# A change to a kernel

A Trainium2 kernel in raw Bass. Each change is traced through the code before it is run; then its result is given, and at the end why.

## The inputs

From the reference program:

~~~python
D_MODEL = 1024
BATCH = 1
SEQ = 512
DEPTH = 1
D_MIX = D_MODEL
N_GROUPS = 4
GROUP = D_MIX // N_GROUPS
HEAD_DIM = 64
LRU_BLOCKS = GROUP // HEAD_DIM
LRU_BLOCK_DIM = GROUP // LRU_BLOCKS
LRU_CONV = 4
LRU_C = 8.0
SC_CONV = 3
FOX_HEADS = GROUP // HEAD_DIM
NSA_HEADS = GROUP // HEAD_DIM
CMP_LEN = 32
CMP_STRIDE = 16
CMP_HIDDEN = 128
SLC_BLOCK = 64
SLC_TOPK = 16
WINDOW = 512
Q_BLOCK = 128
REL_BUCKETS = 32
REL_MAX_DIST = 128
D_FF = ((8 * D_MODEL // 3 + 255) // 256) * 256
NEG_INF = -1e30
BIG = 1e30
RMS_EPS = 1e-6
C_LRU_X = 0
C_LRU_G = C_LRU_X + GROUP
C_SC_B = C_LRU_G + GROUP
C_SC_C = C_SC_B + GROUP
C_SC_X = C_SC_C + GROUP
C_FOX_Q = C_SC_X + GROUP
C_FOX_K = C_FOX_Q + GROUP
C_FOX_V = C_FOX_K + GROUP
C_FOX_F = C_FOX_V + GROUP
C_NSA_Q = C_FOX_F + FOX_HEADS
C_NSA_KV = C_NSA_Q + GROUP
C_NSA_G = C_NSA_KV + 6 * HEAD_DIM
N_IN = C_NSA_G + 3 * NSA_HEADS
DEPTH_2 = 4
N_MIXERS = 3
GRID_W = 64
EPS = 1e-6
CONV_WIDTH = 31
NAT_HEADS = 16
NAT_MAX_KH = 8
NAT_KW = 16
def setup_inputs(seed=0):
    out = dict(first_inputs(seed))
    for name, value in second_inputs(seed + 1).items():
        if name != "x":
            out[name + "_2"] = value
    return out
def setup_inputs(seed=0):
    import zlib
    import numpy as np
    out = dict(_drawn_inputs(seed))
    spreads = {}
    factors = {'lru_b_gates': 8.0,
     'fox_f_bias': 27.944,
     'fox_qk_norm': 4.907,
     'nsa_qk_norm': 5.835,
     'nsa_gate_bias': 8.0,
     'norm_ffn': 3.622,
     'norm1_g_2': 2.846,
     'conv_b_in_2': 3.824,
     'conv_ln_g_2': 3.867,
     'conv_ln_b_2': 3.996,
     'nat_q_norm_g_2': 8.0,
     'nat_k_norm_g_2': 8.0,
     'nat_rpb_2': 50.414,
     'ret_gn_g_2': 26.617,
     'norm2_g_2': 5.169,
     'conv_dw_b_2': 3.264,
     'ffn_dw_b_2': 5.319}
    for name, (base, spread) in spreads.items():
        noise = np.random.default_rng([zlib.crc32(name.encode()), seed]).standard_normal(out[name].shape)
        drawn = base * np.exp(spread * noise) if base else spread * noise
        out[name] = __import__('jax').numpy.asarray(drawn.astype(out[name].dtype))
    for name, factor in factors.items():
        out[name] = (out[name] * factor).astype(out[name].dtype)
    return out
~~~

## The kernel

This version passes the check below. Parts that the changes do not touch are left out, as marked.

~~~python
import itertools
import math
from collections import deque
from contextlib import ExitStack
import numpy as np
import concourse.bass as bass
from concourse import mybir
T = 512
D = 1024
DC = 8
FFC = 22
EPS = 1e-6
NEG = -1.0e30
ML = 896
# ... lines 15 to 19 left out
NKEY = 256
NAT_KEYS = (0, 64, 192, 256)
# ... lines 22 to 35 left out
    out, at = {}, 0
# ... lines 37 to 70 left out
    def __init__(self, aps, free=()):
        self.spare = deque((ap, free) for ap in aps)
    def get(self):
        return Slot(self, *self.spare.popleft())
class Slot:
    def __init__(self, ring, ap, free):
        self.ring, self.ap, self.free = ring, ap, free
    def done(self, *events):
        self.ring.spare.append((self.ap, events))
# ... lines 80 to 82 left out
    def wait_ge(self, sem, value):
        if self.passed.get(id(sem), 0) < value:
            self.passed[id(sem)] = value
            self.e.wait_ge(sem, value)
class Count:
    def wait_ge(self, *a):
        return self
    def then_inc(self, *a):
        return self
# ... lines 92 to 96 left out
def build(nc, wst, xin, prm, cst, gatew, cmpw1, cmpw2, relm, natb, rope, dist, out):
# ... lines 98 to 101 left out
    MUL, ADD, SUB, MAX, MIN = ALU.mult, ALU.add, ALU.subtract, ALU.max, ALU.min
    AX = mybir.AxisListType.X
    with ExitStack() as ctx:
        def sb(name, shape, dt=f32):
# ... lines 106 to 116 left out
        PT = sb("PT", [128, 2, 4, T])
        BI = sb("BI", [128, 4, ML])
# ... lines 119 to 129 left out
        PSB = [ctx.enter_context(nc.psum_tensor(f"PS{i}", [128, T], f32)) for i in range(8)]
# ... lines 131 to 136 left out
        dve_made, act_made, pool_made, pe_made = sem("dve_made"), sem("act_made"), sem("pool_made"), sem("pe_made")
        out_stored = sem("out_stored")
        counted, value = {}, {}
        def did(s, *events, by=1):
            n = counted.get(id(s), 0) + by
            counted[id(s)] = n
            for event in events:
                value[event] = (s, n)
            return s, by
        def at(event):
            return value.get(event, (None, 0)) if counted["dry"] else value[event]
# ... lines 148 to 163 left out
        def half(ap, p):
            return ap[64 * p:64 * p + 64, :]
# ... lines 166 to 171 left out
        def walk(steps):
            ids = itertools.count()
            def step(name, *args):
                i = next(ids)
                if name in steps:
                    steps[name](i, *args)
                return i
            tiles = Ring([TT[:, i, :] for i in range(NTILE)])
            pads = Ring([PD[:, i, :] for i in range(NPAD)])
            banks = Ring([p[:, :] for p in PSB])
# ... lines 182 to 185 left out
            def small(n=1):
                if state["small"] + n > 128:
                    state["small"] = 0
                a = state["small"]
                state["small"] += n
                return SM[:, a:a + n]
# ... lines 192 to 224 left out
            def later(fn, delay=3, first=False):
                due = state["tile"] + delay
                if not first:
                    bg.append((due, fn))
                    return
                n = len(soon)
                while n and soon[n - 1][0] > due:
                    n -= 1
                soon.insert(n, (due, fn))
# ... lines 234 to 364 left out
            def attend(units, every, beside={}):
                flight = {}
# ... lines 367 to 369 left out
                def scores(n):
                    x = units[n]
                    W = x["W"]
                    pair = banks.get(), banks.get()
                    ss = [rows.get() for _ in range(1 if 2 * W <= T else 2)]
                    sp = [ss[0].ap[:, W * p:W * p + W] if len(ss) == 1 else ss[p].ap[:, 0:W] for p in range(2)]
                    mx, nm, sm, rc = small(2), small(2), small(2), small(2)
                    i = step("pair_scores", x["q"], x["k"], tuple(y[0] for y in x["made"]), x["u"], W, x["extra"],
                             [y.ap for y in pair], [y for z in pair for y in z.free], sp, [y for z in ss for y in z.free],
                             x["bias"], x["bias_made"], mx, nm, sm)
                    for p in range(2):
                        pair[p].done((i, "max", p))
                    st["max"] = (i, "max", 1)
                    flight[n] = (ss, sp, sm, rc, (i, "exp", 1))
                def normalise(n):
                    ss, sp, sm, rc, made = flight[n]
                    i = step("pair_normalise", sp, sm, rc, made, units[n]["gate"](), units[n]["gate_made"]())
                    flight[n] = (ss, sp, (i, "p"))
                def turn(n):
                    ss, sp, made = flight[n]
                    W = units[n]["W"]
                    bks = [banks.get() for _ in ss]
                    slots = [rows.get() for _ in ss]
                    one = len(ss) == 1
                    tp, pp = ([y[0].ap[:, W * p:W * p + W] if one else y[p].ap[:, 0:W] for p in range(2)]
                              for y in (bks, slots))
                    parts = [(slots[m].ap[:, 0:2 * W if one else W], bks[m].ap[:, 0:2 * W if one else W])
                             for m in range(len(ss))]
                    i = step("pair_turn", sp, W // 128, made, tp, [y.free for y in bks], parts,
                             [y for z in slots for y in z.free])
                    for y in ss:
                        y.done((i, "tr", 1))
                    for m, y in enumerate(bks):
                        y.done((i, "pt", m))
                    flight[n] = (slots, pp, (i, "pt", len(ss) - 1))
                def values(n):
                    x = units[n]
                    slots, pp, made = flight.pop(n)
                    ob, ob_free = x["ob"]()
                    i = step("pair_values", ob, x["u"], [x["v"](j) for j in range(x["W"] // 128)], pp, x["start"],
                             x["stop"], (made, *(y[0] for y in x["v_made"]), *ob_free))
                    for y in slots:
                        y.done((i, "pv"))
                    if x["after"] is not None:
                        x["after"]((i, "pv"))
                def beat(n):
                    def f():
                        if 0 <= n - 3 < len(units):
                            values(n - 3)
                        if 0 <= n - 2 < len(units):
                            turn(n - 2)
                        if 0 <= n - 1 < len(units):
                            normalise(n - 1)
                        if n < len(units):
                            scores(n)
                        if n in beside:
                            beside[n]()
                    return f
# ... lines 428 to 525 left out
            def fg(c, bank, made):
# ... lines 527 to 539 left out
                i0 = step("forget_exp", y.ap[c4], w_.ap[c4], u.ap[c4], e_.ap[c4], (sg, "sig"), free)
# ... lines 541 to 560 left out
            def fox(j, bank, made):
# ... lines 562 to 569 left out
                q, qt = st["fox", 0]
                k, kt = st["fox", 1]
                ob = []
# ... lines 573 to 586 left out
                attend([dict(q=q.ap, k=[k.ap, k.ap], made=(qt, kt), u=u, W=128 * (u + 1), extra=(extra, cum_made),
                             bias=[causal(mask, u)] * 2, bias_made=("cst2",), gate=lambda: None, gate_made=lambda: (),
# ... lines 589 to 658 left out
            def nsa_q(c, bank, made):
                b = tiles.get()
                z = scaled(b.ap, bank, n_mix, made, b.free)
                qt = head_norm(b, z, G8[:, 1:2])
                vt, vtok = st["nv"]
                ob = []
                heads = []
                cmp = {}
                def cmp_scores():
                    sc, b0, b1 = tiles.get(), banks.get(), banks.get()
                    mx, sm, rc = small(8), small(8), small(8)
# ... lines 670 to 674 left out
                def cmp_soft():
                    sc, sm, rc, made = cmp["a"]
                    i = step("cmp_soft", c, sc.ap, sm, rc, made, st["gt"])
                    cmp["a"] = (sc, (i, "p"))
                def cmp_turn():
                    sc, made = cmp["a"]
                    bks, pcs = [], []
# ... lines 682 to 700 left out
                kb, other, kt, swapped = st["nk"]
# ... lines 702 to 707 left out
                for u in (3, 2, 1, 0):
                    for br in range(2):
                        units.append(dict(
                            q=b.ap, k=[kb.ap, other.ap] if br == 0 else [other.ap, kb.ap], made=(qt, kt, swapped), u=u,
                            W=128 * (u + 1), extra=None, bias=[causal(BI[:, 2 * c + p, :], u) for p in range(2)],
# ... lines 713 to 716 left out
                            ob=out, start=(u, br) == (3, 0), stop=False, after=after if (u, br) == (0, 1) else None))
# ... lines 718 to 734 left out
            def ffn(norm, nxt, layer, final=False):
                hid = {}
                cur = {}
                def pair(m, b, made):
# ... lines 739 to 792 left out
            def conv_layer(norm, nxt, ci, bias_free):
# ... lines 794 to 902 left out
                for _ in range(2):
                    y = banks.get()
# ... lines 905 to 907 left out
                for k, (o, _) in enumerate(outs):
# ... lines 909 to 917 left out
                banks.spare.extend(ys.spare)
                linear(mv, 8, residual(nxt), wide=True)
                return tuple(x for _, free in stage.spare for x in free)
            def nat_layer(norm, nxt, bias_free):
                mv = [None] * 8
                cur = {}
                slot_free = [bias_free] * 4
                turned = Ring([PT[:, i, j, :] for i in range(2) for j in range(4)], (*pt_free[0], *pt_free[1]))
                def evac(m, bank, made):
# ... lines 927 to 932 left out
                    if kind == 0:
                        for h in (2 * c, 2 * c + 1):
                            fetch(BI[:, h % 4, 0:3 * NKEY], natb[h, :, :], bias_in[h % 4], ("nat_in", h),
                                  *slot_free[h % 4])
                    if kind < 2:
                        cur[kind] = (b, head_norm(b, z, G8[:, 2:3] if kind == 0 else pcol("nat_k")))
                        return
                    v0, v1 = tiles.get(), tiles.get()
                    toks = []
                    def tokens(src, n, dst):
                        bank = banks.get()
                        i = step("to_tokens", src, n, z, dst.ap, dst.free, bank.ap, bank.free)
                        bank.done((i, "tok"))
                        toks.append((i, "tok"))
                        return i
                    def go():
                        tokens(b.ap, 4, v0)
                        b.done((tokens(b.ap[:, 64:448], 3, v1), "tr"))
                    later(go, first=True)
# ... lines 952 to 989 stand in the diff
                        for x in (q, k, v0, v1):
                            x.done((i, "pv"))
                        pt_free[0] = pt_free[1] = ((i, "pv"),)
                        y = tiles.get()
                        i = step("copy_out", y.ap.rearrange("p (r c) -> p r c", c=64),
                                 ob.ap.rearrange("p (c r) -> p r c", r=8), ((i, "pv"), *y.free))
                        ob.done((i, "y"))
# ... lines 997 to 1013 stand in the diff
                st["lg"] = (i, "lg")
                linear(mv, 8, residual(nxt), wide=True, late=7)
                return (st["max"],)
            def ret_layer(norm, nxt, bias_free):
                fetch(cosv, rope[0, :, :], bias_in[1], "cos", *bias_free)
                fetch(sinv, rope[1, :, :], bias_in[2], "sin", *bias_free)
                fetch(dv, dist, bias_in[3], "dist", *bias_free)
                mvs = [None] * 8
                dm_free = [bias_free]
                rt = G8[:, 4:8]
                def start():
                    norm_stats(norm)
                    st["rope"] = step("rope_scale", norm["rs"].ap, norm["rs_made"])
                    def turn():
                        bank = banks.get()
                        i = step("rs_tokens", norm["rs"].ap, norm["rs_made"], rt, bank.ap, bank.free)
                        bank.done((i, "rt"))
                        norm["z"] = (i, "tr")
                        st["rt"] = (i, "rt")
                    later(turn, 8)
                def head(h):
                    qk, vts, gs, cur = {}, [], [], {}
                    pt = h % 2
# ... lines 1037 to 1039 left out
                    later(decay, 20)
                    def rotate(m, bank, made):
# ... lines 1042 to 1049 left out
                        c, i0 = cur["c"]
                        x1 = qk[m - 1][0]
                        i = step("rotate_2", bank.ap, x.ap, a.ap, x1.ap, c.ap, (*x.free, *a.free), made, i0)
# ... lines 1053 to 1056 left out
                    def scores(j):
                        def f():
                            bank = banks.get()
                            i = step("ret_scores", j, [qk[n][0].ap for n in range(4)], (qk[1][1], qk[3][1]), bank.ap,
                                     bank.free, pt, (st["dm"], *pt_free[pt]))
                            bank.done((i, "p"))
                            if j == 3:
                                cur["p"] = (i, "p")
                                dm_free[0] = (cur["p"],)
                                for n in range(4):
                                    qk[n][0].done((i, "mm"))
                        return f
# ... lines 1069 to 1073 left out
                    def values(u):
                        bank = banks.get()
                        i = step("ret_values", u, [v.ap for v, _ in vts], (cur["p"], vts[3][1]), pt, bank.ap, bank.free,
                                 small(6), cur["mv"][:, 2 * u:2 * u + 2], cur["rs"][:, u:u + 1])
                        cur["o", u] = (bank, (i, "rs"))
                        if u == 3:
                            pt_free[pt] = ((i, "mm"),)
                            for v, _ in vts:
                                v.done((i, "mm"))
# ... lines 1083 to 1089 left out
                    def beat(u):
                        def f():
                            if u == 0:
                                cur["mv"], cur["rs"] = small(8), small(4)
                            if u < 4:
                                values(u)
                            if u > 0:
                                centre(u - 1)
                        return f
# ... lines 1099 to 1147 left out
        def tensor(e):
            w = Waits(e)
            def mac(i, o, after, first, last, b, j, h, l, events):
# ... lines 1151 to 1157 left out
                if events:
                    t.then_inc(*did(pe_made, *events))
            def mac_tokens(i, o, after, first, last, b, j, t, h, l, events):
# ... lines 1161 to 1168 left out
                if events:
                    t.then_inc(*did(pe_made, *events))
            def rsqrt(i, rs, rs_free, acc, made, mat, n, bank, bank_free):
                for event in bank_free:
# ... lines 1173 to 1175 left out
                e.matmul(bank, mat, acc, start=True, stop=True).then_inc(*did(pe_made, (i, "mm")))
            def turn4(src, bank, n, event):
                for b in range(n):
                    t = e.transpose(bank[:, 128 * b:128 * b + 128], src[:, 128 * b:128 * b + 128], ident)
                t.then_inc(*did(pe_made, event))
            def to_tokens(i, src, n, made, dst, dst_free, bank, bank_free):
                for event in bank_free:
# ... lines 1183 to 1185 left out
                turn4(src, bank, n, (i, "tr"))
            def pair_scores(i, q, k, made, u, W, extra, pair, pair_free, sp, s_free, bias, bias_made, mx, nm, sm):
                for event in (*pair_free, *made):
                    w.wait_ge(*at(event))
                for p in range(2):
                    t = e.matmul(pair[p][:, 0:W], half(q, p)[:, 128 * u:128 * u + 128], half(k[p], p)[:, 0:W],
                                 start=True, stop=extra is None)
                    if extra is None:
                        t.then_inc(*did(pe_made, (i, "sc", p)))
                if extra is not None:
                    pick, cum_made = extra
                    w.wait_ge(*at(cum_made))
                    for p, (sel, cum) in enumerate(pick):
                        e.matmul(pair[p][:, 0:W], sel, cum[:, 0:W], start=False, stop=True).then_inc(
                            *did(pe_made, (i, "sc", p)))
            def pair_turn(i, sp, n, made, tp, bank_free, parts, slot_free):
                for event in bank_free[0]:
                    w.wait_ge(*at(event))
                w.wait_ge(*at(made))
                for p in range(2):
                    if p and len(parts) == 2:
                        for event in bank_free[1]:
                            w.wait_ge(*at(event))
                    for j in range(n):
                        t = e.transpose(tp[p][:, 128 * j:128 * j + 128], sp[p][:, 128 * j:128 * j + 128], ident)
                    t.then_inc(*did(pe_made, (i, "tr", p)))
            def pair_values(i, o, u, v, pp, start, stop, after):
                for event in after:
                    w.wait_ge(*at(event))
                for j in range(len(v)):
                    for p in range(2):
# ... lines 1217 to 1241 stand in the diff
                w.wait_ge(*at("gw"))
                for event in (*b0_free, *b1_free):
                    w.wait_ge(*at(event))
                e.matmul(b0, GW[:, 128 * c:128 * c + 128], xc, start=True, stop=True).then_inc(
                    *did(pe_made, (i, "m0")))
                e.matmul(b1, GW[:, 256 + 128 * c:384 + 128 * c], xc, start=True, stop=True).then_inc(
                    *did(pe_made, (i, "m1")))
            def gates(i, g, made, bank, bank_free):
                for event in bank_free:
                    w.wait_ge(*at(event))
                w.wait_ge(*at(made))
                turn4(g, bank, 4, (i, "tr"))
            def cmp_product(i, l0, bk, bk_free, blk, made):
# ... lines 1255 to 1262 left out
                t.then_inc(*did(pe_made, (i, "mm")))
            def cmp_kv(i, hid, made, b0, b0_free, ht, ht_free, b1, b1_free, b2, b2_free, sq, sq_free):
# ... lines 1265 to 1267 left out
                e.transpose(b0[:, 0:64], hid[0:64, 0:128], ident[0:64, 0:64]).then_inc(*did(pe_made, (i, "tr")))
# ... lines 1269 to 1272 left out
                e.matmul(b1[:, 0:31], W2[:, 0:128], ht[:, 0:31], start=True, stop=True).then_inc(
                    *did(pe_made, (i, "mk")))
                e.matmul(b2[0:31, 0:64], ht[:, 32:63], W2[:, 128:192], start=True, stop=True).then_inc(
                    *did(pe_made, (i, "mv")))
            def cmp_norm(i, sq, made, bk, bk_free, r, r_free):
# ... lines 1278 to 1280 left out
                e.matmul(bk[:, 0:31], bones, sq[:, 0:31], start=True, stop=True).then_inc(*did(pe_made, (i, "mm")))
            def cmp_scores(i, c, q, made, sc, sc_free, b0, b0_free, b1, b1_free, mx):
                for event in (*made, *b0_free, *b1_free):
                    w.wait_ge(*at(event))
                for p, bk in enumerate((b0, b1)):
                    for u in range(4):
                        t = e.matmul(bk[:, 32 * u:32 * u + 31], half(q, p)[:, 128 * u:128 * u + 128],
                                     half(KC, p)[:, 0:31], start=True, stop=True)
                    t.then_inc(*did(pe_made, (i, "m", p)))
            def cmp_turn(i, sc, made, bks, pcs):
                pr = by31(sc[:, 0:256], 8)
                for p, (bk, bk_free) in enumerate(bks):
# ... lines 1293 to 1297 left out
                    t.then_inc(*did(pe_made, (i, "tr") if p else (i, "tr", 0)))
            def cmp_values(i, o, pc, after):
                for event in after:
                    w.wait_ge(*at(event))
                e.matmul(o, VC[0:31, 0:64], pc[0:31, 0:T], start=False, stop=True).then_inc(*did(pe_made, (i, "mm")))
            def pe_taps(i, dgs, dg_made, pad, u_made, bk, bk_free, event):
# ... lines 1304 to 1309 left out
                t.then_inc(*did(pe_made, event))
            def add_up(i, k, d, d_free, o, o_made):
# ... lines 1312 to 1315 left out
                e.matmul(d, ones, o, start=k == 0, stop=k == 7).then_inc(*did(pe_made, (i, "mm")))
# ... lines 1317 to 1327 left out
            def ret_values(i, u, v, made, pt, bank, bank_free, s6, mv, rs):
# ... lines 1329 to 1332 left out
                t.then_inc(*did(pe_made, (i, "mm")))
            def ret_out(i, c, os, made, bank, bank_free, g, g_made, gain):
# ... lines 1335 to 1339 left out
                t.then_inc(*did(pe_made, (i, "tr")))
            walk(dict(
                mac=mac, mac_tokens=mac_tokens, rs_tokens=rs_tokens, rsqrt=rsqrt, to_tokens=to_tokens, pair_scores=pair_scores, pair_turn=pair_turn,
                pair_values=pair_values, lru_gates=lru_gates,
                nat_scores=nat_scores, nat_turn=nat_turn, nat_values=nat_values, gates=gates, cmp_product=cmp_product, cmp_kv=cmp_kv, cmp_norm=cmp_norm, cmp_scores=cmp_scores,
                cmp_turn=cmp_turn, cmp_values=cmp_values, pe_taps=pe_taps, add_up=add_up, ret_scores=ret_scores,
                ret_values=ret_values, ret_out=ret_out))
        def scalar(e):
            w = Waits(e)
            table = [None]
# ... lines 1350 to 1354 left out
            def split_block(i, b):
# ... lines 1356 to 1358 left out
                e.activation(WH[:, b % NSPLIT, :], RAW[:, b % NRAW, :], ACT.Copy).then_inc(*did(hi_made, ("hi", b)))
            def split_to(i, k, src, made):
                w.wait_ge(*at(made))
                e.activation(HH[:, k, :], src, ACT.Copy).then_inc(*did(act_made, (i, "hi")))
            def norm_chunk(i, k, gain, x_made, first, s, s_free, sq, total):
# ... lines 1364 to 1366 left out
                if first:
                    e.activation(XH[:, k, :], x, ACT.Copy, scale=gain).then_inc(*did(act_made, (i, "hi")))
                for event in s_free:
                    w.wait_ge(*at(event))
                e.activation(s, x, ACT.Square).then_inc(*did(act_made, (i, "sq")))
            def rsqrt(i, rs, rs_free, acc, made, mat, n, bank, bank_free):
# ... lines 1373 to 1377 left out
                e.activation(rs, bank, ACT.Ln, scale=1.0 / n, bias=eps).then_inc(*did(act_made, (i, "ln")))
                w.wait_ge(*at((i, "ln")))
                e.activation(rs, rs, ACT.Exp, scale=-0.5).then_inc(*did(act_made, (i, "rs")))
# ... lines 1381 to 1384 left out
            def two_squares(i, acc, acc_free, s, s_free, a, b, made):
# ... lines 1386 to 1389 left out
                for event in s_free:
# ... lines 1391 to 1393 left out
            def to_tokens(i, src, n, made, dst, dst_free, bank, bank_free):
                for event in dst_free:
                    w.wait_ge(*at(event))
                w.wait_ge(*at((i, "tr")))
                e.activation(dst[:, 0:128 * n], bank[:, 0:128 * n], ACT.Copy).then_inc(*did(act_made, (i, "tok")))
            def pair_scores(i, q, k, made, u, W, extra, pair, pair_free, sp, s_free, bias, bias_made, mx, nm, sm):
                ln_exp()
                w.wait_ge(*at((i, "neg")))
                for p in range(2):
                    e.activation(sp[p], sp[p], ACT.Exp, scale=1.0, bias=nm[:, p:p + 1],
                                 accum_out=sm[:, p:p + 1]).then_inc(*did(act_made, (i, "exp", p)))
            def pair_turn(i, sp, n, made, tp, bank_free, parts, slot_free):
                for event in slot_free:
                    w.wait_ge(*at(event))
# ... lines 1408 to 1425 stand in the diff
                    w.wait_ge(*at(event))
                e.activation(o, src, ACT.Sigmoid, scale=1.0, bias=bias).then_inc(*did(act_made, (i, "sig")))
            def gelu(i, b, made):
                table[0] = ACT.Gelu_apprx_tanh
                w.wait_ge(*at(made))
                e.activation(b, b, ACT.Gelu_apprx_tanh).then_inc(*did(act_made, (i, "f")))
            def gelu_from(i, b, b_free, bank, made):
                table[0] = ACT.Gelu_apprx_tanh
                for event in b_free:
                    w.wait_ge(*at(event))
                w.wait_ge(*at(made))
                e.activation(b, bank, ACT.Gelu_apprx_tanh).then_inc(*did(act_made, (i, "f")))
            def taps(i, o, free, bank, src, made, name, c, nch, n, bias):
                w.wait_ge(*at(made))
                e.activation(bank, src[:, n - 1:n - 1 + T], ACT.Identity, scale=pcol(name, (n - 1) * nch + c),
                             bias=bias).then_inc(*did(act_made, (i, n - 1)))
            def ffn_taps(i, bank, pad, made, layer, ch):
                w.wait_ge(*at(made))
                e.activation(bank, pad[:, 1:513], ACT.Identity, scale=pcol("ffn_dw_w", 132 * layer + 44 + ch),
                             bias=pcol("ffn_dw_b", 44 * layer + ch)).then_inc(*did(act_made, (i, "c")))
            def silu(i, b, made):
                table[0] = ACT.Silu
                w.wait_ge(*at(made))
                e.activation(b, b, ACT.Silu).then_inc(*did(act_made, (i, "f")))
            def decay_gains(i):
                ln_exp()
                w.wait_ge(*at("lru_abs"))
                e.activation(c_e, c_ab, ACT.Exp, scale=-1.0).then_inc(*did(act_made, "lru_e"))
                w.wait_ge(*at("lru_u"))
                e.activation(c_l, c_u, ACT.Ln).then_inc(*did(act_made, "lru_ln"))
            def lru_gates(i, c, xc, made, r, r_free, g, g_free, th, th_free, b0, b0_free, b1, b1_free):
                table[0] = ACT.Tanh
# ... lines 1458 to 1460 left out
                e.activation(r, b0, ACT.Sigmoid, bias=pcol("lru_b", c)).then_inc(*did(act_made, (i, "r")))
# ... lines 1462 to 1464 left out
                e.activation(g, b1, ACT.Sigmoid, bias=pcol("lru_b", 2 + c)).then_inc(*did(act_made, (i, "i")))
# ... lines 1466 to 1469 left out
                e.activation(th, r, ACT.Tanh, scale=c_NL[:, c:c + 1]).then_inc(*did(act_made, (i, "th")))
            def lru_roots(i, c, xc, r, g, th, made):
                ln_exp()
                e.activation(r, r, ACT.Exp, scale=c_L[:, c:c + 1]).then_inc(*did(act_made, (i, "a")))
                w.wait_ge(*at((i, "max")))
                e.activation(xc, xc, ACT.Ln).then_inc(*did(act_made, (i, "l1")))
                e.activation(th, th, ACT.Ln, scale=2.0).then_inc(*did(act_made, (i, "l2")))
            def lru_scan(i, xc, r, g, th, j):
                ln_exp()
                w.wait_ge(*at((i, "less")))
                e.activation(th, th, ACT.Exp, scale=0.5).then_inc(*did(act_made, (i, "root")))
            def forget_exp(i, y, w_, u, e_, made, free):
                ln_exp()
                w.wait_ge(*at((i, "abs")))
                e.activation(e_, u, ACT.Exp, scale=-1.0).then_inc(*did(act_made, (i, "e")))
# ... lines 1485 to 1499 left out
            def cmp_norm(i, sq, made, bk, bk_free, r, r_free):
# ... lines 1501 to 1504 left out
                e.activation(r[:, 0:31], bk[:, 0:31], ACT.Ln, scale=1.0 / 64, bias=eps).then_inc(
                    *did(act_made, (i, "ln")))
                w.wait_ge(*at((i, "ln")))
                e.activation(r[:, 0:31], r[:, 0:31], ACT.Exp, scale=-0.5).then_inc(*did(act_made, (i, "rs")))
            def cmp_scores(i, c, q, made, sc, sc_free, b0, b0_free, b1, b1_free, mx):
# ... lines 1510 to 1512 left out
                e.activation(pr, pr, ACT.Exp).then_inc(*did(act_made, (i, "exp")))
# ... lines 1514 to 1532 left out
            def ln_rsqrt(i, var, made):
# ... lines 1534 to 1537 left out
                e.activation(var, var, ACT.Exp, scale=-0.5).then_inc(*did(act_made, (i, "rs")))
            def ln_out(i, k, o, made, y, y_free, gain, bias):
# ... lines 1540 to 1543 left out
                e.activation(y, o, ACT.Silu, scale=gain, bias=bias).then_inc(*did(act_made, (i, "silu")))
                w.wait_ge(*at((i, "silu")))
                e.activation(HH[:, k, :], y, ACT.Copy).then_inc(*did(act_made, (i, "hi")))
            def ret_gains(i, e_, u, l, w_, lg, nl):
                ln_exp()
                e.activation(e_, dec, ACT.Exp, scale=-math.log(2.0)).then_inc(*did(act_made, (i, "e")))
                w.wait_ge(*at((i, "u")))
                e.activation(l, u, ACT.Ln).then_inc(*did(act_made, (i, "l")))
            def decay(i, nl, lg, lg_made, free):
                ln_exp()
                w.wait_ge(*at((i, "min")))
                e.activation(dm, dm, ACT.Exp).then_inc(*did(act_made, (i, "dm")))
            def to_values(i, v, bank, rt, after):
                for event in after:
                    w.wait_ge(*at(event))
                e.activation(v, bank, ACT.Copy, scale=rt).then_inc(*did(act_made, (i, "v")))
            def ret_values(i, u, v, made, pt, bank, bank_free, s6, mv, rs):
                ln_exp()
                w.wait_ge(*at((i, "stats")))
                e.activation(rs, mv[:, 1:2], ACT.Ln, scale=1.0, bias=eps).then_inc(*did(act_made, (i, "ln")))
                w.wait_ge(*at((i, "ln")))
                e.activation(rs, rs, ACT.Exp, scale=-0.5).then_inc(*did(act_made, (i, "rs")))
# ... lines 1566 to 1573 left out
        def vector(e):
# ... lines 1575 to 1585 left out
            def norm_chunk(i, k, gain, x_made, first, s, s_free, sq, total):
# ... lines 1587 to 1594 left out
                if k and not (first and k % 2):
                    w.wait_ge(*at((i, "sq")))
                    w.wait_ge(*at(total))
                    e.tensor_tensor(sq, sq, s, ADD).then_inc(*did(dve_made, (i, "sum")))
            def add_x(i, m, bank, made):
                for event in made:
                    w.wait_ge(*at(event))
                e.tensor_tensor(X[:, m, :], bank, X[:, m, :], ADD).then_inc(*did(dve_made, (i, "x")))
# ... lines 1603 to 1609 left out
            def pair_scores(i, q, k, made, u, W, extra, pair, pair_free, sp, s_free, bias, bias_made, mx, nm, sm):
                for event in (*s_free, *bias_made):
                    w.wait_ge(*at(event))
                for p in range(2):
                    w.wait_ge(*at((i, "sc", p)))
                    e.tensor_tensor_reduce(out=sp[p], in0=pair[p][:, 0:W], in1=bias[p], scale=1.0, scalar=-3.0e38,
                                           op0=ADD, op1=MAX, accum_out=mx[:, p:p + 1]).then_inc(
                        *did(dve_made, (i, "max", p)))
                w.wait_ge(*at((i, "max", 1)))
                e.tensor_scalar(nm, mx, -1.0, None, MUL).then_inc(*did(dve_made, (i, "neg")))
            def pair_normalise(i, sp, sm, rc, made, gate, gate_made):
                w.wait_ge(*at(made))
                e.reciprocal(rc, sm).then_inc(*did(dve_made, (i, "rc")))
                for event in gate_made:
                    w.wait_ge(*at(event))
                w.wait_ge(*at((i, "rc")))
                for p in range(2):
                    if gate is None:
                        t = e.tensor_scalar(sp[p], sp[p], rc[:, p:p + 1], None, MUL)
# ... lines 1629 to 1653 stand in the diff
            def taps(i, o, free, bank, src, made, name, c, nch, n, bias):
                for event in free:
                    w.wait_ge(*at(event))
                for j in range(n - 2, -1, -1):
                    w.wait_ge(*at((i, j + 1)))
                    e.scalar_tensor_tensor(bank if j else o, src[:, j:j + T], pcol(name, j * nch + c), bank, MUL,
                                           ADD).then_inc(*did(dve_made, (i, j), *(() if j else ((i, "taps"),))))
            def times_bank(i, o, bank, b, after):
                for event in after:
                    w.wait_ge(*at(event))
                e.tensor_tensor(o, bank, b, MUL).then_inc(*did(dve_made, (i, "m")))
            def times(i, o, b, o_made, b_made):
                w.wait_ge(*at(o_made))
                w.wait_ge(*at(b_made))
                e.tensor_tensor(o, o, b, MUL).then_inc(*did(dve_made, (i, "m")))
            def decay_gains(i):
                w.wait_ge(*at("prm"))
                e.scalar_tensor_tensor(c_ab, lam, -1.0, lam, MUL, MAX).then_inc(*did(dve_made, "lru_abs"))
                w.wait_ge(*at("lru_e"))
                e.tensor_scalar(c_u, c_e, 1.0, 1.0, MUL, ADD).then_inc(*did(dve_made, "lru_u"))
                w.wait_ge(*at("lru_u"))
                e.tensor_scalar(c_w, c_u, 1.0, 1e-30, SUB, ADD).then_inc(*did(dve_made, "lru_w"))
# ... lines 1676 to 1678 left out
                e.tensor_scalar(c_l, c_l, 1e-30, None, ADD).then_inc(*did(dve_made, "lru_l"))
# ... lines 1680 to 1685 left out
                e.tensor_scalar(c_u, lam, -1.0, 0.0, MUL, MAX).then_inc(*did(dve_made, "lru_pos"))
                w.wait_ge(*at("lru_pos"))
                e.tensor_tensor(c_L, c_L, c_u, ADD).then_inc(*did(dve_made, "lru_soft"))
# ... lines 1689 to 1692 left out
            def lru_roots(i, c, xc, r, g, th, made):
# ... lines 1694 to 1697 left out
                e.tensor_scalar(xc, th, 1.0, None, ADD).then_inc(*did(dve_made, (i, "one")))
                e.tensor_scalar(th, th, 1e-30, None, MAX).then_inc(*did(dve_made, (i, "max")))
            def lru_scan(i, xc, r, g, th, j):
# ... lines 1701 to 1705 left out
                e.tensor_tensor_scan(xc, r, g, 0.0, MUL, ADD).then_inc(*did(dve_made, (i, "h")))
            def gates(i, g, made, bank, bank_free):
                w.wait_ge(*at((i, "tr")))
# ... lines 1709 to 1714 left out
            def forget_exp(i, y, w_, u, e_, made, free):
# ... lines 1716 to 1718 left out
                e.tensor_scalar(y, y, PRM[c4, POFF["fg_bias"]:POFF["fg_bias"] + 1], None, ADD).then_inc(
# ... lines 1720 to 1722 left out
                e.scalar_tensor_tensor(u, y, -1.0, y, MUL, MAX).then_inc(*did(dve_made, (i, "abs")))
            def forget_log(i, u, e_, l, wt, i0):
                w.wait_ge(*at((i0, "e")))
                e.tensor_scalar(u, e_, 1.0, 1.0, MUL, ADD).then_inc(*did(dve_made, (i, "u")))
                w.wait_ge(*at((i, "u")))
                e.tensor_scalar(wt, u, 1.0, 1e-30, SUB, ADD).then_inc(*did(dve_made, (i, "w")))
                w.wait_ge(*at((i, "w")))
                e.reciprocal(wt, wt).then_inc(*did(dve_made, (i, "wr")))
            def forget_sum(i, l, wt, u, e_, w_, cbuf, free, j):
                w.wait_ge(*at((j, "l")))
                e.tensor_scalar(l, l, 1e-30, None, ADD).then_inc(*did(dve_made, (i, "l")))
# ... lines 1734 to 1744 left out
                e.tensor_tensor_scan(cbuf, u, w_, 0.0, MUL, ADD).then_inc(*did(dve_made, (i, "cum")))
# ... lines 1746 to 1844 left out
                e.tensor_tensor(o, two, po, ADD).then_inc(*did(dve_made, (i, "half")))
# ... lines 1846 to 2019 left out
def kernel(**inp):
# ... lines 2021 to 2044 left out
    W = {"w_in": np.concatenate(parts, axis=1), "w_out": np.concatenate([g["w_out"][0][128 * k:128 * k + 128] for k in OUT_ORDER])}
# ... lines 2046 to 2075 left out
    at = 0
# ... lines 2077 to 2133 left out
    row, col = np.arange(128) % 8, np.arange(128) // 8
# ... lines 2135 to 2154 left out
~~~

## The check

Each version is built for the chip and then run in the instruction-level simulator with its race detector on. The run must end, and the outputs must be finite and agree with the reference within bounds. A version can fail by a data race, a semaphore race, a deadlock, NaN or inf, wrong values, a read of memory that it has not written, or a refusal by the build. The simulator fills memory that was never written with NaN and refuses most reads of bytes that still belong to an earlier tile.

## Change 1, to the kernel above

~~~diff
--- before.py
+++ after.py
@@ -952,38 +952,45 @@
                     (q, qt), (k, kt) = cur[0], cur[1]
                     flight = {}
                     blocks = [(v0, 0), (v0, 1)], [(v1, 0), (v1, 1)], [(v1, 1), (v1, 2)], [(v0, 2), (v0, 3)]
-                    def scores(u):
+                    def scores(n):
+                        us = (2 * n, 2 * n + 1)
                         pair = banks.get(), banks.get()
-                        s = tiles.get()
-                        mx, nm, sm, rc = small(2), small(2), small(2), small(2)
-                        table = (0, 1, 1, 2)[u]
-                        bias = [BI[:, (2 * c + p) % 4, NKEY * table:NKEY * table + NKEY] for p in range(2)]
-                        i = step("nat_scores", q.ap, k.ap, (qt[0], kt[0]), u, [x.ap for x in pair],
-                                 [y for x in pair for y in x.free], s.ap, s.free, bias, 2 * c, mx, nm, sm)
+                        ss = tiles.get(), tiles.get()
+                        mx, nm, sm, rc = small(4), small(4), small(4), small(4)
+                        bias = [[BI[:, (2 * c + p) % 4, NKEY * x:NKEY * x + NKEY] for p in range(2)]
+                                for x in ((0, 1), (1, 2))[n]]
+                        i = step("nat_scores", q.ap, k.ap, (qt[0], kt[0]), us, [x.ap for x in pair],
+                                 [y for x in pair for y in x.free], [s.ap for s in ss], [y for s in ss for y in s.free],
+                                 bias, 2 * c, mx, nm, sm)
                         for p in range(2):
-                            pair[p].done((i, "max", p))
-                        st["max"] = (i, "max", 1)
-                        flight[u] = (s, sm, rc, (i, "exp", 1))
-                    def normalise(u):
-                        s, sm, rc, made = flight[u]
-                        i = step("nat_normalise", s.ap, sm, rc, made)
-                        flight[u] = (s, (i, "p"))
-                    def turn(u):
-                        s, made = flight[u]
-                        bank, slot = banks.get(), turned.get()
-                        i = step("nat_turn", s.ap, made, slot.ap, slot.free, bank.ap, bank.free)
-                        s.done((i, "tr"))
-                        bank.done((i, "pt"))
-                        flight[u] = (slot, (i, "pt"))
-                    def values(u):
-                        if u == 0:
+                            pair[p].done((i, "max", 1, p))
+                        st["max"] = (i, "max", 1, 1)
+                        flight[n] = (ss, sm, rc, (i, "exp"))
+                    def normalise(n):
+                        ss, sm, rc, made = flight[n]
+                        i = step("nat_normalise", [s.ap for s in ss], sm, rc, made)
+                        flight[n] = (ss, i)
+                    def turn(n):
+                        ss, i0 = flight[n]
+                        bks, slots = (banks.get(), banks.get()), (turned.get(), turned.get())
+                        i = step("nat_turn", [s.ap for s in ss], i0, [x.ap for x in slots],
+                                 [y for x in slots for y in x.free], [x.ap for x in bks], [y for x in bks for y in x.free])
+                        for m in range(2):
+                            ss[m].done((i, "tr", m))
+                            bks[m].done((i, "pt", m))
+                        flight[n] = (slots, i)
+                    def values(n):
+                        if n == 0:
                             cur["ob"] = banks.get()
-                        slot, made = flight.pop(u)
+                        slots, i0 = flight.pop(n)
                         ob = cur["ob"]
-                        v = [[x.ap[:, 128 * n + 64 * p:128 * n + 64 * p + 64] for x, n in blocks[u]] for p in range(2)]
-                        i = step("nat_values", ob.ap, u, v, slot.ap, (made, *toks, *(ob.free if u == 0 else ())))
-                        slot.done((i, "pv"))
-                        if u < 3:
+                        v = [[[x.ap[:, 128 * y + 64 * p:128 * y + 64 * p + 64] for x, y in blocks[u]] for p in range(2)]
+                             for u in (2 * n, 2 * n + 1)]
+                        i = step("nat_values", ob.ap, 2 * n, v, [x.ap for x in slots], i0,
+                                 (*toks, *(ob.free if n == 0 else ())))
+                        for m in range(2):
+                            slots[m].done((i, "pv"))
+                        if n == 0:
                             return
                         for h in (2 * c, 2 * c + 1):
                             slot_free[h % 4] = (st["max"],)
@@ -997,17 +1004,17 @@
                         mv[c] = split_to(c, y.ap, (i, "y"), y)
                     def beat(n):
                         def f():
-                            if n < 4:
+                            if 0 <= n - 3 < 2:
+                                values(n - 3)
+                            if 0 <= n - 2 < 2:
+                                turn(n - 2)
+                            if 0 <= n - 1 < 2:
+                                normalise(n - 1)
+                            if n < 2:
                                 scores(n)
-                            if 0 <= n - 1 < 4:
-                                normalise(n - 1)
-                            if 0 <= n - 2 < 4:
-                                turn(n - 2)
-                            if 0 <= n - 3 < 4:
-                                values(n - 3)
                         return f
-                    for n in range(7):
-                        later(beat(n), 4 + 3 * n)
+                    for n in range(5):
+                        later(beat(n), 4 + 4 * n)
                 linear(norm["mv"], 24, evac, mid=lambda: norm_stats(norm), pace=1)
                 norm_end(norm)
                 i = step("ret_gains", *(small(8) for _ in range(6)))
@@ -1217,25 +1224,30 @@
                         t = e.matmul(half(o, p)[:, 128 * u:128 * u + 128], v[j][p], pp[p][:, 128 * j:128 * j + 128],
                                      start=start and j == 0, stop=stop and j == len(v) - 1)
                 t.then_inc(*did(pe_made, (i, "pv")))
-            def nat_scores(i, q, k, qk_made, u, pair, pair_free, s, s_free, bias, h, mx, nm, sm):
+            def nat_scores(i, q, k, qk_made, us, pair, pair_free, ss, s_free, bias, h, mx, nm, sm):
                 for event in (*pair_free, *qk_made):
                     w.wait_ge(*at(event))
-                a = NAT_KEYS[u]
-                for p in range(2):
-                    e.matmul(pair[p][:, 0:NKEY], half(q, p)[:, 128 * u:128 * u + 128], half(k, p)[:, a:a + NKEY],
-                             start=True, stop=True).then_inc(*did(pe_made, (i, "sc", p)))
-            def nat_turn(i, s, made, slot, slot_free, bank, bank_free):
+                for n, u in enumerate(us):
+                    a = NAT_KEYS[u]
+                    for p in range(2):
+                        e.matmul(pair[p][:, NKEY * n:NKEY * n + NKEY], half(q, p)[:, 128 * u:128 * u + 128],
+                                 half(k, p)[:, a:a + NKEY], start=True, stop=True).then_inc(*did(pe_made, (i, "sc", n, p)))
+            def nat_turn(i, ss, i0, slots, slot_free, bks, bank_free):
                 for event in bank_free:
                     w.wait_ge(*at(event))
-                w.wait_ge(*at(made))
-                turn4(s, bank, 4, (i, "tr"))
-            def nat_values(i, o, u, v, slot, after):
+                for n in range(2):
+                    w.wait_ge(*at((i0, "p", n)))
+                    turn4(ss[n], bks[n], 4, (i, "tr", n))
+            def nat_values(i, o, u0, v, slots, i0, after):
                 for event in after:
                     w.wait_ge(*at(event))
-                for j in range(2):
-                    for p in range(2):
-                        t = e.matmul(half(o, p)[:, 128 * u:128 * u + 128], v[p][j],
-                                     slot[:, 256 * p + 128 * j:256 * p + 128 * j + 128], start=j == 0, stop=j == 1)
+                for n in range(2):
+                    u = u0 + n
+                    w.wait_ge(*at((i0, "pt", n)))
+                    for j in range(2):
+                        for p in range(2):
+                            t = e.matmul(half(o, p)[:, 128 * u:128 * u + 128], v[n][p][j],
+                                         slots[n][:, 256 * p + 128 * j:256 * p + 128 * j + 128], start=j == 0, stop=j == 1)
                 t.then_inc(*did(pe_made, (i, "pv")))
             def lru_gates(i, c, xc, made, r, r_free, g, g_free, th, th_free, b0, b0_free, b1, b1_free):
                 w.wait_ge(*at(made))
@@ -1408,18 +1420,20 @@
                 for m, (slot, bank) in enumerate(parts):
                     w.wait_ge(*at((i, "tr", m if len(parts) == 2 else 1)))
                     e.activation(slot, bank, ACT.Copy).then_inc(*did(act_made, (i, "pt", m)))
-            def nat_scores(i, q, k, qk_made, u, pair, pair_free, s, s_free, bias, h, mx, nm, sm):
+            def nat_scores(i, q, k, qk_made, us, pair, pair_free, ss, s_free, bias, h, mx, nm, sm):
                 ln_exp()
-                for p in range(2):
-                    sp = s[:, NKEY * p:NKEY * p + NKEY]
-                    w.wait_ge(*at((i, "neg")))
-                    e.activation(sp, sp, ACT.Exp, scale=1.0, bias=nm[:, p:p + 1], accum_out=sm[:, p:p + 1]).then_inc(
-                        *did(act_made, (i, "exp", p)))
-            def nat_turn(i, s, made, slot, slot_free, bank, bank_free):
+                for n in range(2):
+                    w.wait_ge(*at((i, "neg", n)))
+                    for p in range(2):
+                        sp, x = ss[n][:, NKEY * p:NKEY * p + NKEY], 2 * n + p
+                        t = e.activation(sp, sp, ACT.Exp, scale=1.0, bias=nm[:, x:x + 1], accum_out=sm[:, x:x + 1])
+                t.then_inc(*did(act_made, (i, "exp")))
+            def nat_turn(i, ss, i0, slots, slot_free, bks, bank_free):
                 for event in slot_free:
                     w.wait_ge(*at(event))
-                w.wait_ge(*at((i, "tr")))
-                e.activation(slot, bank, ACT.Copy).then_inc(*did(act_made, (i, "pt")))
+                for n in range(2):
+                    w.wait_ge(*at((i, "tr", n)))
+                    e.activation(slots[n], bks[n], ACT.Copy).then_inc(*did(act_made, (i, "pt", n)))
             def sigmoid(i, o, src, bias, after):
                 table[0] = ACT.Sigmoid
                 for event in after:
@@ -1629,25 +1643,31 @@
                     else:
                         t = e.tensor_scalar(sp[p], sp[p], rc[:, p:p + 1], gate[p], MUL, MUL)
                 t.then_inc(*did(dve_made, (i, "p")))
-            def nat_scores(i, q, k, qk_made, u, pair, pair_free, s, s_free, bias, h, mx, nm, sm):
+            def nat_scores(i, q, k, qk_made, us, pair, pair_free, ss, s_free, bias, h, mx, nm, sm):
                 for event in s_free:
                     w.wait_ge(*at(event))
                 for p in range(2):
                     w.wait_ge(*at(("nat_in", h + p)))
-                    w.wait_ge(*at((i, "sc", p)))
-                    e.tensor_tensor_reduce(out=s[:, NKEY * p:NKEY * p + NKEY], in0=pair[p][:, 0:NKEY], in1=bias[p],
-                                           scale=1.0, scalar=-3.0e38, op0=ADD, op1=MAX,
-                                           accum_out=mx[:, p:p + 1]).then_inc(*did(dve_made, (i, "max", p)))
-                w.wait_ge(*at((i, "max", 1)))
-                e.tensor_scalar(nm, mx, -1.0, None, MUL).then_inc(*did(dve_made, (i, "neg")))
-            def nat_normalise(i, s, sm, rc, made):
+                for n in range(2):
+                    for p in range(2):
+                        x = 2 * n + p
+                        w.wait_ge(*at((i, "sc", n, p)))
+                        e.tensor_tensor_reduce(out=ss[n][:, NKEY * p:NKEY * p + NKEY],
+                                               in0=pair[p][:, NKEY * n:NKEY * n + NKEY], in1=bias[n][p], scale=1.0,
+                                               scalar=-3.0e38, op0=ADD, op1=MAX, accum_out=mx[:, x:x + 1]).then_inc(
+                            *did(dve_made, (i, "max", n, p)))
+                    w.wait_ge(*at((i, "max", n, 1)))
+                    e.tensor_scalar(nm[:, 2 * n:2 * n + 2], mx[:, 2 * n:2 * n + 2], -1.0, None, MUL).then_inc(
+                        *did(dve_made, (i, "neg", n)))
+            def nat_normalise(i, ss, sm, rc, made):
                 w.wait_ge(*at(made))
                 e.reciprocal(rc, sm).then_inc(*did(dve_made, (i, "rc")))
                 w.wait_ge(*at((i, "rc")))
-                for p in range(2):
-                    sp = s[:, NKEY * p:NKEY * p + NKEY]
-                    t = e.tensor_scalar(sp, sp, rc[:, p:p + 1], None, MUL)
-                t.then_inc(*did(dve_made, (i, "p")))
+                for n in range(2):
+                    for p in range(2):
+                        sp, x = ss[n][:, NKEY * p:NKEY * p + NKEY], 2 * n + p
+                        t = e.tensor_scalar(sp, sp, rc[:, x:x + 1], None, MUL)
+                    t.then_inc(*did(dve_made, (i, "p", n)))
             def two_squares(i, acc, acc_free, s, s_free, a, b, made):
                 w.wait_ge(*at((i, "s1")))
                 e.tensor_tensor(acc, acc, s, ADD).then_inc(*did(dve_made, (i, "sum")))
~~~

### Trace

1. Hunks in order.
 - Walk `nat_layer`: `scores(n)` covers `us=(2n,2n+1)`, with two banks, two tiles and `small(4)` four times. `normalise`, `turn` and `values` work on pairs. Events become `("max",n,p)`, `"exp"`, `("p",n)`, `("tr",n)`, `("pt",n)`.
 - `beat`: five beats at `4+4n`, deepest stage first; it was seven at `4+3n`.
 - PE: `nat_scores` puts two score blocks in each bank, at columns `NKEY*n`. `nat_turn` and `nat_values` loop over two.
 - ACT: four exps with one increment; two copies.
 - DVE: four reduces, two negations, one reciprocal of four columns, four scalings.

2. Index values. n=0 gives us=(0,1) and tables (0,1); n=1 gives us=(2,3) and tables (1,2). Together that is the old `(0,1,1,2)`. Keys `NAT_KEYS` 0, 64, 192, 256 plus 256 end at 512 at most. `blocks[u]` for u in (2n,2n+1) is indexed as before, with `y` in place of the inner `n`, so the names do not clash.

3. Does every waited event have a producer?
 - DVE waits `(i,"sc",n,p)`, which PE increments four times.
 - ACT waits `(i,"neg",n)`, which DVE increments.
 - `normalise` waits `(i,"exp")`, set by the last exp.
 - PE waits `(i0,"p",n)` with i0 the normalise step.
 - ACT waits `(i,"tr",n)`; PE `nat_values` waits `(i0,"pt",n)` with i0 the turn step.
 - `pair[p].done((i,"max",1,p))` names the later of that bank's two reads.
 All names match.

4. Could the new beat order lock? Beat 0: scores(0). Beat 1: normalise(0), scores(1). Beat 2: turn(0), normalise(1). Beat 3: values(0), turn(1). Beat 4: values(1). Each stage consumes something issued at least one beat earlier, and within a step the chain goes PE to DVE to ACT, or PE to ACT. No cycle appears in these lines.

5. Ring pressure. Score tiles held: two after beat 0, four after beat 1, two after turn(0) at beat 2, none after turn(1). The old peak was three. NTILE is left out, so the total cannot be formed. q, k, v0, v1 are released at offset 20 instead of 22. Score and turn banks are handed back within the same walk call. `ob` stays out for one beat gap instead of three. `turned` has eight slots, with two taken per turn.

6. Small columns: 16 per scores call and two calls, so 32 per c, as before (4 × 8). `sm` and `rc` die at normalise, one beat later. A 128-column wrap is some four c away in this user's own demand, and the DVE/ACT waits in between order the reuse.

7. BI slots. `slot_free[h % 4] = (st["max"],)` is set at values(1), at offset 20 rather than 22, thus no later than before. `st["max"]` then names this c's last reduce or a later DVE event. Both follow all reads of that table.

8. ACT exps: only the fourth increments. VectorE and ScalarE queues are strict FIFO in the Trainium skill's PSUM page, and the increment fires on completion of the last exp. The consumer `reciprocal(rc, sm)` waits on it, so the four sums are in place. nm columns 0:2 are read by ACT while DVE writes nm 2:4, which are disjoint bytes in SBUF.

9. PSUM flags in the score banks. Bank pair[0] gets `start=True, stop=True` at 0:256, then again at 256:512. The second start clears the bits of the bank but not its data, and nothing accumulates onto 0:256 later. `cmp_scores` likewise places four complete products in one bank. Values are safe on this count. In `nat_values`, each u's two-product group per half ends before the next u starts, because j and p run inside n; p=0 and p=1 use different quadrants.

10. Are the engines kept apart on a score bank? The PE sequence is:
 - sc(0,0) writes pair[0][0:256];
 - sc(0,1) writes pair[1][0:256];
 - sc(1,0) writes pair[0][256:512];
 - sc(1,1) writes pair[1][256:512].
 The only PE waits are `for event in (*pair_free, *qk_made)` before the first. DVE with n=0, p=0 executes `w.wait_ge(*at((i, "sc", n, p)))`, that is sc(0,0), and then reads `pair[p][:, NKEY * n:NKEY * n + NKEY]` = pair[0][0:256]. That wait is met at the first product. Two products on, sc(1,0) writes the same 2 KiB bank on all 128 partitions.

11. Does any line close it? For sc(1,0) to come after the read, PE would have to wait on `(i,"max",0,0)`; it does not. For the read to come after sc(1,0), DVE would have to wait on `(i,"sc",1,0)`; that wait stands only in the n=1 trip. Same for pair[1]: DVE reads 0:256 after sc(0,1) while sc(1,1) is unordered. The old code gave each bank one product and read it after that product, so no such pair existed. The columns are disjoint, but the Trainium skill's PSUM section says a TensorE write and a VectorE read on one bank and quadrant collide whatever the columns, with an error and wrong read data, and that guarding must be by bank.

12. Is the overlap likely in time? The PE issues four products back to back, while DVE begins its 256-column read after the first. The read is therefore live while the third product runs, on the first call for c=0. It recurs for every c and both n.

13. Turn banks: each `bks[n]` takes one `turn4` and is read after its own `("tr",n)`, in its own bank. `ob` is read by `copy_out` only after `(i,"pv")` of the second values. No further conflict.

14. Weighing. Names, indices, lifetimes and flags hold. The one unordered pair is the PE write of pair[p][256:512] against the DVE read of pair[p][0:256], in the first `nat_scores`. The bytes do not overlap, so a detector that looked only at bytes would let it by; by bank it is a conflict. The forecast is a PSUM bank conflict, reported as a data race.

Verdict before the run: it fails with a data race (chance of passing: 35 in 100).

### Result

The version failed with a data race.

~~~text
PsumBankConflict: PSUM bank conflict (core 0): DVE READ(PS1) and the earlier PE WRITE(PS1) both use PSUM bank 1, partitions 0-31, and nothing orders them: the earlier instruction is PE instruction #5030 and engine DVE is only synchronized with PE instructions through #5028.
Prior Instruction I-16872 :  PE Matmult out=[dt.float32@PS1_set+256:[[512, 128], [1, 256]]] in=[dt.float32@TT_set+1088:[[9216, 64], [1, 256]], dt.float32@TT_set+3200:[[9216, 64], [1, 128]]] start_tensor_calc=True stop_tensor_calc=True tile_size=(64, 128) tile_position=(0, 0)  update:S[pe_made]++1
Current Instruction I-3029 : DVE TENSOR_TENSOR_REDUCE_ADD_MAX wait:S[pe_made]>=422 out=[dt.float32@TT_set+512:[[9216, 128], [1, 256]], dt.float32@SM_set+112:[[160, 128], [1, 1]]] in=[dt.float32@PS1_set:[[512, 128], [1, 256]], dt.float32@BI_set:[[3584, 128], [1, 256]], -300000000000000000000000000000000000000, 1] isa_opcode=174 verify=True op_name=TENSOR_TENSOR_REDUCE_ADD_MAX rd1_en=True subdim=0 shape=CustomDveShape.TTSS imm2=0.0 row=1 perf_max=0 stateful=False 
~~~

## Trying a fix

Steps 10 and 11 already found this. PE #5030, writing `PS1_set+256`, is sc(1,0); the DVE reduce on `PS1_set` waits `pe_made` >= 422, sc(0,0), covering PE only through #5028. Each bank's reads must wait for its second product, `("sc", 1, p)`.

~~~diff
--- before.py
+++ after.py
@@ -1652,5 +1652,5 @@
                     for p in range(2):
                         x = 2 * n + p
-                        w.wait_ge(*at((i, "sc", n, p)))
+                        w.wait_ge(*at((i, "sc", 1, p)))
                         e.tensor_tensor_reduce(out=ss[n][:, NKEY * p:NKEY * p + NKEY],
                                                in0=pair[p][:, NKEY * n:NKEY * n + NKEY], in1=bias[n][p], scale=1.0,
~~~

Both products of bank p now precede its two reads, and `("max", 1, p)` still guards its return. PE has no wait between the four products, so the later count should add no deadlock. Columns, tiles and banks taken are unchanged. A second start keeps the first block's data. The main risk is a fault hidden behind this one, in the reordered beats, the earlier release of BI or the rings; the trace found none there. Chance of passing: 87 in 100.

The patched version passed the check.

The run confirms that waiting on `("sc", 1, p)` cures the conflict and that the beats and pair layout hold in the simulator; the patched version was not run on a chip. It keeps the whole change and gives up only the overlap of the n=0 reduce on bank p with PE work up to sc(1,p). "must wait for its second product" is too strong: PE could instead wait on `(i, "max", 0, p)` before sc(1,p).

## Why change 1 failed

The Trainium skill's PSUM page requires engines to be kept apart by bank and quadrant, not by column. Before the change each bank held one product per call, DVE read it after that product, and `pair_free` ordered the next write.

A chip would be exposed too (not run): the same page says such an overlap raises `PSUM_COLLISION` and returns wrong read data, even at disjoint columns.

The trace in hindsight. The forecast was right, by the real cause. Steps 10 and 11 decided it, and both hold.

Recounted: beats end at offset 20 against 22, small columns 32 against 32, turned slots 8.

Step 12's "c=0" is not shown by the message; bias offset 0 fits any even c. Step 5 left the tile total open because NTILE is not printed, and step 6's wrap distance counts only this user. The result settles step 14's doubt whether the check goes by bytes or by bank: by bank. The pass of the patched version agrees with the names, indices and lifetimes closed earlier, and no second fault showed.

To carry over. When a change packs two matmul outputs into one PSUM bank, check that every VectorE or ScalarE access to that bank, read or write, is ordered against every matmul into the same bank and quadrant, for instance by waiting for the last one, because disjoint columns do not separate the engines.
